# A change to a kernel

A Trainium2 kernel in raw Bass. Each change is traced through the code before it is run; then its result is given, and at the end why.

## The inputs

From the reference program:

~~~python
D_MODEL = 1024
BATCH = 1
SEQ = 256
DEPTH = 4
N_MIXERS = 3
MEM_LEN = 256
BLOCK = 128
ROPE_THETA = 10000.0
NEG = -1e30
LN_EPS = 1e-5
RMS_EPS = 1e-6
A_HEADS = 16
A_KV_HEADS = 4
A_HEAD_DIM = 64
A_WINDOW = 128
LRU_WIDTH = D_MODEL
LRU_BLOCKS = 4
LRU_BLOCK_W = LRU_WIDTH // LRU_BLOCKS
LRU_CONV = 4
LRU_C = 8.0
C_HEADS = 8
C_NOPE = 128
C_ROPE = 64
C_V = 128
C_Q_RANK = 384
C_KV_RANK = 256
X_HEADS = 4
X_HEAD_DIM = D_MODEL // X_HEADS
D_FF = 2816
FFN_CONV = 3
ALPHA = (2.0 * DEPTH) ** 0.25
BETA = (8.0 * DEPTH) ** -0.25
N_A = (DEPTH + 2) // 3
N_B = (DEPTH + 1) // 3
N_C = DEPTH // 3
DEPTH_2 = 2
HEAD_DIM = 64
N_HEADS_TOTAL = D_MODEL // HEAD_DIM
N_MEM_HEADS = 4
N_MIX_HEADS = N_HEADS_TOTAL - N_MEM_HEADS
D_MIX = N_MIX_HEADS * HEAD_DIM
D_MEMQ = N_MEM_HEADS * HEAD_DIM
MEM_TOKENS = 256
CONV_WIDTH = 3
Q_BLOCK = 128
DILATED_BRANCHES = ((128, 1), (512, 4), (2048, 16))
N_MIXERS_2 = 2
N_A_LAYERS = (DEPTH_2 + 1) // 2
N_B_LAYERS = DEPTH_2 // 2
NORM_EPS = 1e-6
def setup_inputs(seed=0):
    out = dict(first_inputs(seed))
    for name, value in second_inputs(seed + 1).items():
        if name != "x":
            out[name + "_2"] = value
    return out
def setup_inputs(seed=0):
    import zlib
    import numpy as np
    out = dict(_drawn_inputs(seed))
    spreads = {}
    factors = {'a_sinks': 4.158,
     'b_conv_b': 6.776,
     'b_b_rgate': 8.0,
     'b_b_igate': 8.0,
     'c_q_norm': 8.0,
     'c_kv_norm': 8.0,
     'f_conv_b': 8.0,
     'norm_mem_2': 4.576,
     'conv_b_2': 2.719}
    for name, (base, spread) in spreads.items():
        noise = np.random.default_rng([zlib.crc32(name.encode()), seed]).standard_normal(out[name].shape)
        drawn = base * np.exp(spread * noise) if base else spread * noise
        out[name] = __import__('jax').numpy.asarray(drawn.astype(out[name].dtype))
    for name, factor in factors.items():
        out[name] = (out[name] * factor).astype(out[name].dtype)
    return out
~~~

## The kernel

This version passes the check below. Parts that the changes do not touch are left out, as marked.

~~~python
from contextlib import ExitStack, contextmanager
import concourse.bass as bass
from concourse import mybir
F32 = mybir.dt.float32
F32R = mybir.dt.float32r
ACT = mybir.ActivationFunctionType
ALU = mybir.AluOpType
AX = mybir.AxisListType.X
P = 128
SEQ = 256
TB = SEQ // P
D = 1024
KT = D // P
DEPTH = 4
DEPTH_2 = 2
ALPHA = (2.0 * DEPTH) ** 0.25
LN_EPS = 1e-5
RMS_EPS = 1e-6
FF = 2816
FT = FF // P
TAPS = 3
A_HEADS, A_KV, HD = 16, 4, 64
C_HEADS, C_NOPE, C_ROPE, C_V, C_QR, C_KVR = 8, 128, 64, 128, 384, 256
X_HEADS, X_HD = 4, 256
LRU_TAPS, LRU_C = 4, 8.0
MIX_HEADS, MEM_HEADS = 12, 4
D_MIX, D_MEMQ = MIX_HEADS * HD, MEM_HEADS * HD
UNIT = 1024
RING = 6
AHEAD = 4
BANK = 512
class Count:
    def __init__(self, prog, name, by=1):
        self.prog, self.by, self.n = prog, by, 0
        self.sem = prog.ctx.enter_context(prog.nc.semaphore(name))
    def up(self, ins):
        ins.then_inc(self.sem, self.by)
        self.n += 1
        return self.now()
    def now(self):
        return (self, self.n, self.prog.loop is not None)
    def at(self, n):
        return (self, n, self.prog.loop is not None)
class Lane:
    def __init__(self, prog, eng, name):
        self.prog, self.eng = prog, eng
        self.done = Count(prog, name)
        self.seen = {}
    def wait(self, *marks):
        for m in marks:
            if isinstance(m, list):
                self.wait(*m)
                continue
            count, n, inside = m
            if n <= 0 and not inside:
                continue
            key = (count, inside)
            if self.seen.get(key, -1) >= n:
                continue
            self.seen[key] = n
            if inside:
                i, per = self.prog.loop
                self.eng.wait_ge(count.sem, i * (per[count] * count.by) + n * count.by)
            else:
                self.eng.wait_ge(count.sem, n * count.by)
    def __call__(self, after, issue):
        self.wait(*after)
        return self.done.up(issue(self.eng))
class Program:
    def __init__(self, nc, ctx):
        self.nc, self.ctx, self.loop = nc, ctx, None
        self.pe = Lane(self, nc.tensor, "pe_done")
        self.act = Lane(self, nc.scalar, "act_done")
        self.dve = Lane(self, nc.vector, "dve_done")
        self.pool = Lane(self, nc.gpsimd, "pool_done")
        self.sp = Lane(self, nc.sync, "sp_done")
        self.lanes = [self.pe, self.act, self.dve, self.pool, self.sp]
    @contextmanager
    def repeat(self, times, per):
        start = {c: c.n for c in per}
        for lane in self.lanes:
            lane.seen = {k: v for k, v in lane.seen.items() if not k[1]}
        with self.nc.Fori(0, times) as i:
            self.loop = (i, per)
            yield i
        self.loop = None
        for c, n in per.items():
            assert c.n - start[c] == n, (c.sem, c.n - start[c], n)
            c.n = start[c] + n * times
        for lane in self.lanes:
            lane.seen = {k: v for k, v in lane.seen.items() if not k[1]}
    def sbuf(self, name, shape, dt=F32):
        return self.ctx.enter_context(self.nc.sbuf_tensor(name, shape, dt))
class Split:
    def __init__(self, prog, name, tiles):
        self.hi = prog.sbuf(name + "_hi", [P, tiles, SEQ], F32R)
        self.lo = prog.sbuf(name + "_lo", [P, tiles, SEQ], F32R)
        self.ready, self.busy = [[]] * tiles, []
class WeightStream:
    def __init__(self, prog, total):
        self.prog, self.total = prog, total
        self.raw = prog.sbuf("w_raw", [P, RING, UNIT])
        self.hi = prog.sbuf("w_hi", [P, RING, UNIT], F32R)
        self.lo = prog.sbuf("w_lo", [P, RING, UNIT], F32R)
        self.landed = [Count(prog, f"w_landed{s}", 16) for s in range(RING)]
        self.hi_done = Count(prog, "w_hi_done")
        self.lo_done = Count(prog, "w_lo_done")
        self.used = Count(prog, "w_used")
        self.next = 0
        self.split_next = 0
        self.hold = None
    def counts(self, units):
        per = {c: units // RING for c in self.landed}
        per.update({self.hi_done: units, self.lo_done: units, self.used: units})
        return per
    def skip(self, units):
        self.next += units
        self.split_next += units
    def split(self):
        v, p = self.split_next, self.prog
        self.split_next += 1
        if v >= self.total and p.loop is None:
            return
        s = v % RING
        p.act.wait(self.landed[s].at(v // RING + 1), self.used.at(v - RING + 1))
        self.hi_done.up(p.nc.scalar.copy(self.hi[:, s, :], self.raw[:, s, :]))
        p.dve.wait(self.hi_done.at(v + 1))
        self.lo_done.up(p.nc.vector.tensor_tensor(
            self.lo[:, s, :], self.raw[:, s, :], self.hi[:, s, :].bitcast(F32), ALU.subtract))
    def catch_up(self):
        last = self.next - 1 + AHEAD
        if self.hold is not None:
            last = min(last, self.hold + RING - 1)
        while self.split_next <= last:
            self.split()
    def take(self, src):
        u, p = self.next, self.prog
        self.next += 1
        s, (_, k, n) = u % RING, src.shape
        p.sp.wait(self.lo_done.at(u - RING + 1))
        self.landed[s].up(p.nc.sync.dma_start(
            self.raw[:, s, 0:k * n].rearrange("p (k n) -> p k n", k=k), src))
        self.catch_up()
        p.pe.wait(self.lo_done.at(u + 1))
        return [t[:, s, 0:k * n].rearrange("p (k n) -> p k n", k=k) for t in (self.hi, self.lo)]
def product(nc, out, stat, mov, first, last):
    nc.tensor.matmul(out, stat[0], mov[0], start=first, stop=False)
    nc.tensor.matmul(out, stat[0], mov[1], start=False, stop=False)
    return nc.tensor.matmul(out, stat[1], mov[0], start=False, stop=last)
def rows(ap, n=P):
    return ap.rearrange("(k p) n -> p k n", p=n)
class Model:
    def __init__(self, nc, ctx, t, total):
# ... lines 154 to 162 left out
        self.psum = ctx.enter_context(nc.psum_tensor("psum", [P, 8, BANK], F32))
# ... lines 164 to 168 left out
        self.xt = Split(p, "xt", KT)
# ... lines 170 to 193 left out
        self.stat = p.sbuf("stat", [P, 2, 4, 4])
# ... lines 195 to 204 left out
    def load(self, dst, src, after=(), count=None):
        if count is None:
            count = self.loads[self.load_turn % len(self.loads)]
            self.load_turn += 1
            self.pool.wait(count.now())
        self.pool.wait(*after)
        with self.nc.allow_non_contiguous_dma(reason="small parameter"):
            ins = self.nc.gpsimd.dma_start(dst, src)
        return count.up(ins)
    def bank(self, wide=False):
        k = self.turn % 8 if wide else 4 + self.turn % 4
        self.turn += 1
        self.pe.wait(*self.bank_free[k])
        return k
# ... lines 219 to 240 left out
        at = 0
# ... lines 242 to 251 left out
    def turn_params(self):
        for src, r, at in self.par_jobs:
            k = self.bank()
            m = self.pe([self.par_loaded, self.consts],
                        lambda e: e.transpose(self.psum[:, k, 0:r], src, self.ident[0:r, 0:r]))
            m = self.act([m], lambda e: e.copy(self.par[:, at:at + r], self.psum[:, k, 0:r]))
            self.bank_free[k] = [m]
        self.par_ready = m
        self.dve.wait(m)
    def cols(self, name, off, n):
        a = self.col[name] + off
        return self.par[:, a:a + n]
    def split_out(self, dst, tiles, src, after=(), scale=None):
        hi, lo = dst.hi[:, tiles, :], dst.lo[:, tiles, :]
        m = self.act([*after, *dst.busy], lambda e: e.copy(hi, src))
        m2 = self.dve([m], lambda e: e.tensor_tensor(lo, src, hi.bitcast(F32), ALU.subtract))
        for j in range(tiles.start, tiles.stop):
            dst.ready[j] = [m2]
        return m2
    def to_features(self, src, ntiles, dst, tile0, after, gain=None, bias=None):
        banks, marks = {}, {}
# ... lines 273 to 310 left out
    def split_scaled(self, dst, f, tiles, nt, m):
        self.fresh_busy[f] = [self.split_out(dst, tiles, self.fresh[:, f, 0:nt, :], [m])]
    def rsqrt(self, src, col, eps, after):
        r = self.norm[:, col:col + 2]
        m = self.dve(after, lambda e: e.tensor_scalar(r, src, eps, None, ALU.add))
        return self.pool([m, self.half_neg], lambda e: e.tensor_tensor(r, r, self.eps_pow[:], ALU.pow))
    def feature_out(self, out, unit, x, x0=0):
        hi, lo = unit
        n = hi.shape[1]
        for k in range(n):
            self.pe.wait(x.ready[x0 + k])
            ins = product(self.nc, out, (hi[:, k, :], lo[:, k, :]),
                          (x.hi[:, x0 + k, :], x.lo[:, x0 + k, :]), k == 0, k == n - 1)
        return ins
    def token_out(self, outs, units, x, ktiles):
        k0 = 0
        for src in units:
# ... lines 328 to 337 left out
        x.busy = [m]
# ... lines 339 to 373 left out
        x.busy = [m]
        return m1
    def project_tokens(self, w, col0, n, x):
        kn = 2 if n > 256 else 4 if n > P else KT
        ks = [self.bank() for _ in range(TB)]
        outs = [self.psum[:, k, 0:n] for k in ks]
        units = [rows(w)[:, j:j + kn, col0:col0 + n] for j in range(0, KT, kn)]
        m = self.token_out(outs, units, x, KT)
        return ks, outs, m
# ... lines 383 to 389 left out
        self.w.hold = self.w.next
        for b in range(TB):
            part_done(b, 0, m)
        units = [self.w.take(src) for src in half(1)]
# ... lines 394 to 404 left out
        self.w.hold = None
        x.busy = [m]
# ... lines 407 to 416 left out
        done = self.dve([m], lambda e: e.tensor_tensor(dst, dst, swap, ALU.add))
        self.swap_busy = [done]
        return m, done
    def turn_half(self, half, ntiles, dst, done):
        m = self.turn_tokens(lambda b, i: self.tok[:, b, half * BANK + i * P:half * BANK + (i + 1) * P],
                             ntiles, dst, [done])
        self.tok_half_busy[half] = self.tok_busy
        return m
    def rotated(self, w, col, n, half, dst, waiting):
        ks, outs, m = self.project_tokens(w, col, n, self.xt)
        for b in range(TB):
            read, done = self.rope(outs[b], n // HD, b, self.tok[:, b, half * BANK:half * BANK + n].rearrange(
                "p (h d) -> p h d", d=HD), [m, *self.tok_half_busy[half]])
            self.bank_free[ks[b]] = [read]
        if waiting is not None:
            self.turn_half(*waiting)
        return (half, n // P, dst, done)
    def turn_tokens(self, src, ntiles, dst, after):
# ... lines 435 to 446 left out
        return m1
    def attend(self, groups, per, score, value, dst, ready, scale=1.0, mask=False, row_add=None,
               sink=None):
        nc = self.nc
# ... lines 451 to 462 left out
        for g in range(len(groups) + 2):
# ... lines 464 to 499 left out
            if scored is not None:
                for i, h in enumerate(heads):
# ... lines 502 to 509 left out
                    m = self.pe.done.up(ins)
                    mt = self.act([m, *pt_busy[s]], lambda v: v.copy(
                        self.pt[:, s, i, 0:width], self.psum[:, k, 0:width]))
                    self.bank_free[k] = [mt]
                scored = (s, heads, tiles, mt)
            current = None
            if g < len(groups):
                s, (heads, tiles) = g % 2, groups[g]
                n = per * TB
                mx, nm, sm, rs = (self.stat[:, s, q, 0:n] for q in range(4))
                sources, es = [], None
                for i, (h, k, m) in enumerate(banks):
                    src = self.psum[:, k, :]
                    if mask:
                        e = self.e[:, s, i, :]
                        if row_add is None:
                            m = self.dve([m], lambda v: v.scalar_tensor_tensor(
                                e[:, 0:width], src[:, 0:width], scale, self.mask[:, 0:width],
                                ALU.mult, ALU.add))
                        else:
                            for b in range(TB):
                                m = self.dve([m], lambda v: v.scalar_tensor_tensor(
# ... lines 532 to 535 left out
                        for b in range(TB):
                            m = self.dve([m] if b == 0 else [], lambda v: v.tensor_reduce(
                                mx[:, TB * i + b:TB * i + b + 1], src[:, keys[b]], AX, ALU.max))
                    else:
                        m = self.dve([m], lambda v: v.tensor_reduce(
                            mx[:, TB * i:TB * i + TB], src.rearrange("p (b n) -> p b n", b=TB), AX, ALU.max))
                    sources.append((src, k))
                if sink is not None:
                    h0 = heads[0] * TB
                    m = self.dve([m], lambda v: v.tensor_tensor(mx, mx, sink[:, h0:h0 + n], ALU.max))
                nm_done = m = self.dve([m], lambda v: v.tensor_scalar(
                    nm, mx, -(1.0 if mask else scale), None, ALU.mult))
                if sink is not None:
                    es = self.small[:, s, 0:n]
                    m = self.dve([m], lambda v: v.tensor_tensor(es, nm, sink[:, h0:h0 + n], ALU.add))
                    self.act([m], lambda v: v.activation(es, es, ACT.Exp))
                for i, (src, k) in enumerate(sources):
                    for b in range(TB):
                        m = self.act([nm_done], lambda v: v.activation(
                            self.e[:, s, i, keys[b]], src[:, keys[b]], ACT.Exp,
                            bias=nm[:, TB * i + b:TB * i + b + 1], scale=1.0 if mask else scale,
                            accum_out=sm[:, TB * i + b:TB * i + b + 1]))
                    if not mask:
# ... lines 559 to 562 left out
    def norm_sink(self, l, k):
        t, busy = self.t, self.row_busy
        ld1 = self.load(self.gain_row[:], t["ln_g"][l, k].partition_broadcast(P), busy)
        ld2 = self.load(self.bias_row[:], t["ln_b"][l, k].partition_broadcast(P))
        self.rows_in = [ld1, ld2]
# ... lines 568 to 570 left out
        def part(b, c, mark):
            cs = slice(c * BANK, (c + 1) * BANK)
            z = self.n_tok[:, b, :]
            if b == TB - 1 and c == 1:
                self.norm_apply(0)
            m = self.dve([mark, *self.x_ready, *self.n_busy], lambda e: e.scalar_tensor_tensor(
                z[:, cs], self.x_tok[:, b, cs], ALPHA, self.psum[:, 2 * b + c, :], ALU.mult, ALU.add))
            self.bank_free[2 * b + c] = [m]
            m = self.dve([m], lambda e: e.bn_stats(stats[:, b, 6 * c:6 * c + 6], z[:, cs]))
            if c == 1:
                m = self.dve([m], lambda e: e.bn_aggr(mv[:, b, :], stats[:, b, :]))
# ... lines 582 to 586 left out
    def norm_apply(self, b):
        m, z, mean, r = self.normed[b]
        self.normed[b] = self.dve([m], lambda e: e.tensor_scalar(z, z, mean, r, ALU.subtract, ALU.mult))
    def norm_finish(self, l, k, last=False):
        idx = l * 3 + k
        self.norm_apply(1)
        done = self.normed[1]
        if not last:
            self.to_features(lambda b, j: self.n_tok[:, b, j * P:(j + 1) * P], KT, self.xt, 0,
                             self.normed, self.cols("ln_g", idx * KT, KT), self.cols("ln_b", idx * KT, KT))
            pe_read = self.pe.done.now()
        for b in range(TB):
            z, x = self.n_tok[:, b, :], self.x_tok[:, b, :]
            m = self.pool([done, *self.rows_in], lambda e: e.tensor_tensor(x, z, self.gain_row[:], ALU.mult))
            m = self.pool([m], lambda e: e.tensor_tensor(x, x, self.bias_row[:], ALU.add))
        self.x_ready = self.row_busy = [m]
        self.n_busy = [m] if last else [m, pe_read]
    def rms(self, src, width, dst, after, col, busy=()):
        before = self.act.done.now()
        squares = self.e[:].rearrange("p a b n -> p (a b n)")
        for b in range(TB):
            m = self.act([*after, before], lambda e: e.activation(
                squares[:, b * D:b * D + width], src(b), ACT.Square,
                accum_out=self.norm[:, col + b:col + b + 1]))
        m = self.dve([m], lambda e: e.tensor_scalar(
            self.norm[:, col:col + 2], self.norm[:, col:col + 2], 1.0 / width, None, ALU.mult))
        r = self.rsqrt(self.norm[:, col:col + 2], col + 2, RMS_EPS, [m])
        for b in range(TB):
            m = self.dve([r, *busy], lambda e: e.tensor_scalar(
                dst(b), src(b), self.norm[:, col + 2 + b:col + 3 + b], None, ALU.mult))
        return m
    def log1p(self, e, s, w, after):
        m = self.dve(after, lambda v: v.tensor_scalar(w, e, 2.0, None, ALU.add))
        m = self.dve([m], lambda v: v.reciprocal(w, w))
        m = self.dve([m], lambda v: v.tensor_tensor(s, e, w, ALU.mult))
        m = self.dve([m], lambda v: v.tensor_tensor(w, s, s, ALU.mult))
        m = self.dve([m], lambda v: v.tensor_scalar(e, w, 1.0 / 15, None, ALU.mult))
        for c in (13, 11, 9, 7, 5, 3):
            m = self.dve([m], lambda v: v.scalar_tensor_tensor(e, e, 1.0 / c, w, ALU.add, ALU.mult))
        m = self.dve([m], lambda v: v.scalar_tensor_tensor(s, e, 1.0, s, ALU.add, ALU.mult))
        return self.dve([m], lambda v: v.tensor_scalar(s, s, 2.0, None, ALU.mult))
    def mem_keys_values(self):
# ... lines 629 to 636 left out
        for c in range(2):
            ks, outs, m = self.project_tokens(t["mem_w_kv"], D + c * BANK, BANK, self.xt)
            for b in range(TB):
                m1 = self.act([m], lambda e: e.copy(self.mem_v[:, b, c * BANK:(c + 1) * BANK], outs[b]))
                self.bank_free[ks[b]] = [m1]
        self.mem_ready = m1
    def load_mask(self, name):
        src = self.t[name]
        self.mask_in = [self.load(self.mask[:, 0:P], src[0:P, 0:P], [self.dve.done.now()]),
                        self.load(self.mask[:, P:P + SEQ], src[P:SEQ, :])]
    def sliding_attention(self, j, part_done):
# ... lines 648 to 650 left out
        m = self.load(self.small[:, 4, 0:A_HEADS], t["a_sinks"][j].partition_broadcast(P))
        sink = self.qrt[:, 0, 0:A_HEADS * TB]
        self.dve([m], lambda e: e.tensor_copy(
            sink.rearrange("p (h b) -> p h b", b=TB),
            self.small[:, 4, 0:A_HEADS].unsqueeze(2).broadcast_to([P, A_HEADS, TB])))
        kw = A_KV * HD
        ks, outs, m = self.project_tokens(w, 2 * BANK, kw, self.xt)
        for b in range(TB):
            keys = self.tok[:, b, 0:2 * kw].rearrange("p (h c d) -> p h c d", c=2, d=HD)
# ... lines 660 to 664 left out
        for c in range(2):
            waiting = self.rotated(w, c * BANK, BANK, 1 - c, self.qt[:, 4 * c:4 * c + 4, :], waiting)
        ks, outs, m = self.project_tokens(w, 2 * BANK + kw, kw, self.xt)
        for b in range(TB):
            m1 = self.act([m], lambda e: e.copy(self.v[:, b, 0:kw], outs[b]))
            self.bank_free[ks[b]] = [m1]
        m = self.turn_half(*waiting)
        self.tok_busy = [self.pe.done.now()]
        def score(h, out):
            p0, n = (h % 2) * HD, h // (A_HEADS // A_KV)
            for b in range(TB):
                o = out(b)
                ins = nc.tensor.matmul(o, self.qt[p0:p0 + HD, h // 2, b * P:(b + 1) * P],
                                       self.kt[p0:p0 + HD, n, 0:o.shape[1]], start=True, stop=True)
            return ins
        def value(h):
            n = h // (A_HEADS // A_KV)
            return [(0, (h % 2) * HD, HD, lambda c: self.v[:, c, n * HD:(n + 1) * HD])]
        self.attend([([2 * g, 2 * g + 1], slice(g, g + 1)) for g in range(A_HEADS // 2)], 2,
                    score, value, self.xt, [m, m1], HD ** -0.5, mask=True, sink=sink)
        self.out_project(t["a_w_o"][j], self.xt, part_done)
    def recurrent_block(self, part_done):
# ... lines 687 to 701 left out
        for j in range(2 * KT):
            k = self.bank()
            out = self.psum[:, k, 0:SEQ]
            unit = self.w.take(rows(w)[:, :, j * P:(j + 1) * P])
            m = self.w.used.up(self.feature_out(out, unit, self.xt))
            if j < KT:
                m = self.act([m], lambda e: e.activation(gate[:, j, :], out, ACT.Gelu_apprx_tanh))
            else:
                i = j - KT
                tap = lambda q: lru(q * KT + i)
# ... lines 712 to 717 left out
            self.bank_free[k] = [m]
        self.xt.busy = [self.w.used.now()]
        self.split_out(self.xt, slice(0, KT), u[:], [m])
        th = self.pt[:].rearrange("p a b (c n) -> p (a b c) n", n=SEQ)
        gates = {}
        for half in range(2):
            for name, dst, bias in (("b_w_rgate", r, b_r), ("b_w_igate", ig, b_i)):
                wg = t[name][0].rearrange("h (k p) n -> p (h k) n", p=P)
                hi, lo = self.w.take(wg[:, 4 * half:4 * half + 4, :])
                for blk in range(2):
                    k = self.bank()
                    out = self.psum[:, k, :].rearrange("p (a n) -> p a n", a=2)
                    for a in range(2):
                        for q in range(2):
                            kt = 4 * half + 2 * blk + q
                            self.pe.wait(self.xt.ready[kt])
                            cs = slice(a * P, (a + 1) * P)
                            ins = product(nc, out[:, a, :], (hi[:, 2 * blk + q, cs], lo[:, 2 * blk + q, cs]),
                                          (self.xt.hi[:, kt, :], self.xt.lo[:, kt, :]), q == 0, q == 1)
                    m = self.w.used.up(ins) if blk == 1 else self.pe.done.up(ins)
                    for a in range(2):
                        jt = 4 * half + 2 * blk + a
# ... lines 740 to 742 left out
            gates[half] = m1
        self.xt.busy = [self.w.used.now()]
        for j in range(KT):
            mt = self.act([gates[1], lam_done], lambda e: e.activation(th[:, j, :], r[:, j, :], ACT.Tanh,
                                                                       scale=pos[:, j:j + 1]))
        halves = [slice(0, KT // 2), slice(KT // 2, KT)]
        roots = []
        for h in halves:
            m = self.dve([gates[1]], lambda e: e.tensor_tensor(ig[:, h, :], ig[:, h, :], u[:, h, :], ALU.mult))
            m = self.dve([mt, m], lambda e: e.tensor_scalar(u[:, h, :], th[:, h, :], 1.0, None, ALU.add))
            m = self.dve([m], lambda e: e.reciprocal(u[:, h, :], u[:, h, :]))
            roots.append(self.dve([m], lambda e: e.tensor_tensor(th[:, h, :], th[:, h, :], u[:, h, :], ALU.mult)))
        for j in range(KT):
            ma = self.act([mt], lambda e: e.activation(r[:, j, :], r[:, j, :], ACT.Exp, scale=neg[:, j:j + 1]))
        roots = [self.act([m], lambda e: e.activation(th[:, h, :], th[:, h, :], ACT.Sqrt, scale=2.0))
                 for h, m in zip(halves, roots)]
        for h, m in zip(halves, roots):
# ... lines 760 to 763 left out
            for q in range(h.start, h.stop, 2):
                qs = slice(q, q + 2)
                m = self.dve([m1], lambda e: e.tensor_tensor(u[:, qs, :], u[:, qs, :], gate[:, qs, :], ALU.mult))
                self.split_out(self.xt, qs, u[:, qs, :], [m])
        self.out_project(t["b_w_o"][0], self.xt, part_done)
    def latent_attention(self, part_done):
# ... lines 770 to 773 left out
        for col, n in ((0, 512), (512, width - 512)):
            ks, outs, m = self.project_tokens(t["c_w_down"][0], col, n, self.xt)
            for b in range(TB):
                m1 = self.act([m, *self.tok_busy], lambda e: e.copy(self.tok[:, b, col:col + n], outs[b]))
                self.bank_free[ks[b]] = [m1]
        self.tok_busy = []
# ... lines 780 to 796 left out
        for g in range(C_HEADS // 2):
# ... lines 798 to 800 left out
            for a in range(2):
                h = 2 * g + a
                hi, lo = self.w.take(wq[:, :, h * hw:(h + 1) * hw])
                self.feature_out(flat[:, a, :], (hi[:, :, 0:C_NOPE], lo[:, :, 0:C_NOPE]), self.xt)
                for b in range(TB):
                    tb = slice(b * P, (b + 1) * P)
                    for q in range(3):
                        ins = product(nc, out[:, b, a * C_ROPE:(a + 1) * C_ROPE],
                                      (self.xt.hi[:, q, tb], self.xt.lo[:, q, tb]),
                                      (hi[:, q, C_NOPE:hw], lo[:, q, C_NOPE:hw]), q == 0, q == 2)
                m = self.w.used.up(ins)
            m1 = self.act([m], lambda e: e.copy(self.qt[:, 2 * g:2 * g + 2, :], flat))
            self.bank_free[kf] = [m1]
            qr = self.tok[:, :, g * P:(g + 1) * P]
# ... lines 815 to 821 left out
        for g in range(C_HEADS // 2):
            hi, lo = self.w.take(wkv[:, :, g * 2 * kvw:(g + 1) * 2 * kvw])
            k = self.bank()
            out = self.psum[:, k, :].rearrange("p (a n) -> p a n", a=2)
            for a in range(2):
                cs = slice(a * kvw, a * kvw + C_NOPE)
                ins = self.feature_out(out[:, a, :], (hi[:, :, cs], lo[:, :, cs]), self.xt, 3)
            m = self.pe.done.up(ins)
            m1 = self.act([m], lambda e: e.copy(self.kt[:, 2 * g:2 * g + 2, :], out))
            self.bank_free[k] = [m1]
            k = self.bank()
            out = self.psum[:, k, :].rearrange("p (b n) -> p b n", b=TB)
            part = lambda a, q: a[:, q, :].rearrange("p (h d) -> p h d", h=2)[:, :, C_NOPE:kvw]
            for b in range(TB):
                tb = slice(b * P, (b + 1) * P)
                for q in range(2):
                    ins = product(nc, out[:, b, :].rearrange("p (h d) -> p h d", h=2),
                                  (self.xt.hi[:, 3 + q, tb], self.xt.lo[:, 3 + q, tb]),
                                  (part(hi, q), part(lo, q)), q == 0, q == 1)
            m = self.w.used.up(ins)
            m1 = self.act([m], lambda e: e.copy(self.v[:, :, g * 2 * C_V:(g + 1) * 2 * C_V], out))
            self.bank_free[k] = [m1]
        self.xt.busy = [m]
        def score(h, out):
            p0 = (h % 2) * C_ROPE
            for b in range(TB):
                tb = slice(b * P, (b + 1) * P)
                o = out(b)
                n = o.shape[1]
                nc.tensor.matmul(o, self.qt[:, h, tb], self.kt[:, h, 0:n], start=True, stop=False)
                ins = nc.tensor.matmul(o, self.qrt[p0:p0 + C_ROPE, h // 2, tb],
                                       self.krt[p0:p0 + C_ROPE, 0:n], start=False, stop=True)
            return ins
        self.attend([([2 * g, 2 * g + 1], slice(2 * g, 2 * g + 2)) for g in range(C_HEADS // 2)], 2, score,
                    lambda h: [(h % 2, 0, C_V, lambda c: self.v[:, c, h * C_V:(h + 1) * C_V])],
                    self.xt, [m1], (C_NOPE + C_ROPE) ** -0.5, mask=True)
        self.out_project(t["c_w_o"][0], self.xt, part_done)
    def cross_attention(self, l, part_done):
        t, nc = self.t, self.nc
        m = self.project_features(t["x_w_q"][l], 0, KT, self.qt, self.xt)
        per_head = X_HD // P
        def score(h, out):
            for b in range(TB):
                for q in range(per_head):
                    ins = nc.tensor.matmul(out(b), self.qt[:, per_head * h + q, b * P:(b + 1) * P],
                                           self.mem_kt[:, per_head * h + q, :],
                                           start=q == 0, stop=q == per_head - 1)
            return ins
        def value(h):
            return [(q, 0, P, (lambda q: lambda c: self.mem_v[:, c, h * X_HD + q * P:h * X_HD + (q + 1) * P])(q))
                    for q in range(per_head)]
        self.attend([([h], slice(per_head * h, per_head * (h + 1))) for h in range(X_HEADS)], 1,
                    score, value, self.xt, [m, self.mem_ready], X_HD ** -0.5)
        self.out_project(t["x_w_o"][l], self.xt, part_done)
    def seed_accumulators(self):
        for k in range(4):
            self.pe.wait(self.zeros_done, *self.bank_free[k])
            self.nc.tensor.matmul(self.psum[:, k, :], self.zeros[:, 0:P], self.zeros[:], start=True,
                                  stop=False, skip_group_check=True)
    def feed_forward(self, up, down, params, silu_half):
        nc, w, psum = self.nc, self.w, self.psum
        up, down = rows(up), rows(down)
        c0 = self.col[params]
        conv, act_out = self.qt, self.kt
        hid = self.hid
        for k in range(4, 8):
            self.pe.wait(*self.bank_free[k])
        V, A = self.dve.done, self.act.done
        v0, a0 = V.n, A.n
        VT, AT = 6, 4
        def conv_tile(m, i):
            s = m % 2
            off = (lambda q: slice(c0 + q, c0 + q + 1)) if i is None else \
                  (lambda q: bass.ds(i * 2 + (c0 + q), 1))
            col = (lambda q: self.par[:, off(q)])
            out = psum[:, 4 + s, :].rearrange("p (a n) -> p a n", a=2)
            self.pe.wait(V.at(v0 + VT * (m - 2) + 4))
            if m == 0:
                out = [out[:, 0, :], psum[:, 6, 0:SEQ]]
                units = [w.take(up[:, :, half * FT * P:half * FT * P + P]) for half in range(2)]
                for k in range(KT):
                    self.pe.wait(self.xt.ready[k])
                    for half, (hi, lo) in enumerate(units):
                        ins = product(nc, out[half], (hi[:, k, :], lo[:, k, :]),
                                      (self.xt.hi[:, k, :], self.xt.lo[:, k, :]), k == 0, k == KT - 1)
                        if k == KT - 1:
                            made = w.used.up(ins)
            else:
                out = [out[:, 0, :], out[:, 1, :]]
                for half in range(2):
                    c = slice((half * FT + m) * P, (half * FT + m + 1) * P) if i is None else \
                        bass.ds(i * (2 * P) + (half * FT + m) * P, P)
                    unit = w.take(up[:, :, c])
                    made = w.used.up(self.feature_out(out[half], unit, self.xt))
            self.act.wait(made, V.at(v0 + VT * (m - 2) + 5))
            for half in range(2):
                t = half * FT + m
                base = self.act([], lambda e: e.activation(
                    conv[:, 2 * s + half, :], out[half], ACT.Identity,
                    scale=col((TAPS - 1) * 2 * FT + t), bias=col(TAPS * 2 * FT + t)))
            self.dve.wait(base)
            order = (silu_half, 1 - silu_half)
            for d in range(1, TAPS):
                for half in order:
                    t = half * FT + m
                    cv = conv[:, 2 * s + half, :]
                    self.dve([V.at(V.n - 1)] if d > 1 else [], lambda e: e.scalar_tensor_tensor(
                        cv[:, d:SEQ], out[half][:, 0:SEQ - d], col((TAPS - 1 - d) * 2 * FT + t),
                        cv[:, d:SEQ], ALU.mult, ALU.add))
            conv_done = V.now()
            sil, prod = act_out[:, s, :], act_out[:, 2 + s, :]
            ms = self.act([V.at(V.n - 1)], lambda e: e.activation(sil, conv[:, 2 * s + silu_half, :], ACT.Silu))
            mp = self.dve([ms, conv_done], lambda e: e.tensor_tensor(
                prod, sil, conv[:, 2 * s + 1 - silu_half, :], ALU.mult))
            hi, lo = hid.hi[:, s, :], hid.lo[:, s, :]
            mh = self.act([mp, made], lambda e: e.copy(hi, prod))
            return self.dve([mh], lambda e: e.tensor_tensor(lo, prod, hi.bitcast(F32), ALU.subtract))
        def down_tile(m, i, last=False):
            s = m % 2
            rowsel = slice(m, m + 1) if i is None else bass.ds(i * 2 + m, 1)
            hi, lo = w.take(down[:, rowsel, :])
            self.pe.wait(V.at(v0 + VT * (m + 1)))
            marks = []
            for b in range(TB):
                if last and b > 0:
                    marks.append(self.pe.done.up(ins))
                tb = slice(b * P, (b + 1) * P)
                for c in range(2):
                    cs = slice(c * BANK, (c + 1) * BANK)
                    mov = (hi[:, 0, cs], lo[:, 0, cs])
                    stat = (hid.hi[:, s, tb], hid.lo[:, s, tb])
                    for q, (x, y) in enumerate(((0, 0), (0, 1), (1, 0))):
                        ins = nc.tensor.matmul(psum[:, 2 * b + c, :], stat[x], mov[y], start=False,
                                               stop=last and q == 2, skip_group_check=True)
            return [*marks, w.used.up(ins)]
        self.act.wait(V.at(v0))
        conv_tile(0, None)
        per = w.counts(RING)
        per.update({V: 2 * VT, A: 2 * AT})
        with self.p.repeat((FT - 2) // 2, per) as i:
            for m in (1, 2):
                conv_tile(m, i)
                down_tile(m - 1, i)
        self.w.skip((FT - 2) // 2 * RING - RING)
        conv_tile(FT - 1, None)
        down_tile(FT - 2, None)
        m = down_tile(FT - 1, None, last=True)
        self.xt.busy = [m[-1]]
        for k in range(4, 8):
            self.bank_free[k] = [V.now()]
        return m
    def norm_to_features(self, src, gain, after):
        m = self.rms(lambda b: src[:, b, :], D, lambda b: self.n_tok[:, b, :], after, 8,
                     self.n_busy)
        self.to_features(lambda b, j: self.n_tok[:, b, j * P:(j + 1) * P], KT, self.xt, 0, [m, m], gain)
        self.n_busy = [self.pe.done.now()]
    def add_part(self, b, c, mark):
        h = self.x_tok[:, b, c * BANK:(c + 1) * BANK]
        m = self.dve([mark, *self.x_ready], lambda e: e.tensor_tensor(h, h, self.psum[:, 2 * b + c, :], ALU.add))
        self.bank_free[2 * b + c] = [m]
        if b == TB - 1 and c == 1:
            self.x_ready = [m]
    def second_memory_norm(self):
        m = self.load(self.tok[:], rows(self.t["mem_2"]), [*self.tok_busy])
        tok = lambda b: self.tok[:, b, :]
        return self.rms(tok, D, tok, [m], 12)
    def second_memory_features(self, l, done):
        self.to_features(lambda b, j: self.tok[:, b, j * P:(j + 1) * P], KT, self.xt, 0, [done, done],
                         self.cols("norms_2", (DEPTH_2 + l) * KT, KT))
        self.tok_busy = [self.pe.done.now()]
    def second_memory(self, l):
        w = self.t["w_mem_kv_2"][l]
        self.project_features(w, 0, D_MEMQ // P, self.mem_kt, self.xt)
        ks, outs, m = self.project_tokens(w, D_MEMQ, D_MEMQ, self.xt)
        for b in range(TB):
            m1 = self.act([m], lambda e: e.copy(self.mem_v[:, b, 0:D_MEMQ], outs[b]))
            self.bank_free[ks[b]] = [m1]
        self.mem_ready = m1
    def small_attention(self, heads, qt, kt, v, tile0, ready, **how):
        nc = self.nc
        extra = how.pop("extra", None)
        def score(h, out):
            p0 = (h % 2) * HD
            for b in range(TB):
                o = out(b)
                ins = nc.tensor.matmul(o, qt[p0:p0 + HD, h // 2, b * P:(b + 1) * P],
                                       kt[p0:p0 + HD, h // 2, 0:o.shape[1]], start=True, stop=extra is None)
                if extra is not None:
                    ins = extra(h, p0, o)
            return ins
        self.attend([([2 * g, 2 * g + 1], slice(tile0 + g, tile0 + g + 1)) for g in range(heads // 2)], 2,
                    score, lambda h: [(0, (h % 2) * HD, HD, lambda c: v[:, c, h * HD:(h + 1) * HD])],
                    self.xt, ready, **how)
    def values_2(self, w, col0):
        for c, n in ((0, BANK), (BANK, D_MIX - BANK)):
            ks, outs, m = self.project_tokens(w, col0 + c, n, self.xt)
            for b in range(TB):
                m1 = self.act([m], lambda e: e.copy(self.v[:, b, c:c + n], outs[b]))
                self.bank_free[ks[b]] = [m1]
        return m1
    def forgetting_attention(self):
# ... lines 1023 to 1030 left out
        self.project_features(w, 0, tiles, self.qt, self.xt, scale=HD ** -0.5)
# ... lines 1032 to 1035 left out
        H = MIX_HEADS
# ... lines 1037 to 1043 left out
        m = self.log1p(ab, s, w8, [m])
        m = self.dve([m, m1], lambda e: e.tensor_tensor(lf, neg, s, ALU.subtract))
        m2 = self.project_features(w, 3 * D_MIX + H, D_MEMQ // P, self.qrt, self.xt)
        k = self.bank()
        self.pe.wait(m, l0, one)
        out = self.psum[:, k, 0:2 * H]
        nc.tensor.matmul(out[:, 0:H], tri, lf[:, 0:H], start=True, stop=True)
        nc.tensor.matmul(out[:, H:2 * H], tri, lf[:, H:2 * H], start=True, stop=False)
        m = self.pe.done.up(nc.tensor.matmul(out[:, H:2 * H], ones, lf[:, 0:H], start=False, stop=True))
        csum = self.norm[:, 8:8 + 2 * H]
        m3 = self.dve([m], lambda e: e.tensor_copy(csum, out))
# ... lines 1055 to 1061 left out
        m = self.turn_tokens(lambda b, i: neg_c[:, b, :], 1, self.krt[:].unsqueeze(1), [m4])
        def minus_c(h, p0, out):
            return nc.tensor.matmul(out, self.ident[p0:p0 + HD, p0 + h:p0 + h + 1].broadcast_to([HD, P]),
                                    self.krt[p0:p0 + HD, 0:out.shape[1]], start=False, stop=True)
        self.small_attention(MIX_HEADS, self.qt, self.kt, self.v, 0, [m, m2], mask=True, extra=minus_c,
                             row_add=lambda h, b: csum[:, b * H + h:b * H + h + 1])
        self.row_busy = [self.pe.done.now()]
    def dilated_attention(self):
        t = self.t
        w = t["w_in_dil_2"][0]
        self.load_mask("c_mask_dilated")
        waiting, half = None, 0
        self.tok_half_busy = [self.tok_busy, self.tok_busy]
        for part, dst in ((0, self.qt), (1, self.kt)):
            for c, n in ((0, BANK), (BANK, D_MIX - BANK)):
                waiting = self.rotated(w, part * D_MIX + c, n, half, dst[:, c // P:(c + n) // P, :], waiting)
                half = 1 - half
        self.values_2(w, 2 * D_MIX)
        self.turn_half(*waiting)
        m = self.project_features(w, 3 * D_MIX, D_MEMQ // P, self.qrt, self.xt)
        self.small_attention(MIX_HEADS, self.qt, self.kt, self.v, 0, [m], scale=HD ** -0.5, mask=True)
    def build(self):
        t, p = self.t, self.p
        self.hid = Split(p, "hid", 2)
        self.mem_keys_values()
        self.turn_params()
        self.to_features(lambda b, j: self.x_tok[:, b, j * P:(j + 1) * P], KT, self.xt, 0, self.x_ready * 2)
        self.x_ready.append(self.pe.done.now())
        kinds = [self.sliding_attention, lambda j, f: self.recurrent_block(f),
                 lambda j, f: self.latent_attention(f)]
        for l in range(DEPTH):
            last = l == DEPTH - 1
            kinds[l % 3](l // 3, self.norm_sink(l, 0))
            self.norm_finish(l, 0)
            self.cross_attention(l, self.norm_sink(l, 1))
            self.seed_accumulators()
            self.norm_finish(l, 1)
            if last:
                mem_tok = self.second_memory_norm()
            sink = self.norm_sink(l, 2)
            m = self.feed_forward(t["f_w_up"][l], t["f_w_down"][l], ("f", l), 0)
            if last:
                self.second_memory_features(0, mem_tok)
            for b in range(TB):
                for c in range(2):
                    sink(b, c, m[b])
            self.norm_finish(l, 2, last)
        for l in range(DEPTH_2):
            self.second_memory(l)
            self.norm_to_features(self.x_tok, self.cols("norms_2", l * KT, KT), self.x_ready)
            if l % 2 == 0:
                self.forgetting_attention()
            else:
                self.dilated_attention()
            self.small_attention(MEM_HEADS, self.qrt, self.mem_kt, self.mem_v, D_MIX // P,
                                 [self.mem_ready], scale=HD ** -0.5)
            self.out_project(t["w_out_2"][l], self.xt, self.add_part)
            self.seed_accumulators()
            self.norm_to_features(self.x_tok, self.cols("norms_2", (2 * DEPTH_2 + l) * KT, KT), self.x_ready)
            if l < DEPTH_2 - 1:
                mem_tok = self.second_memory_norm()
            m = self.feed_forward(t["w_up_2"][l], t["w_down_2"][l], ("g", l), 1)
            if l < DEPTH_2 - 1:
                self.second_memory_features(l + 1, mem_tok)
            for b in range(TB):
                for c in range(2):
                    self.add_part(b, c, m[b])
        m0 = self.load(self.gain_row[:], t["norm_final_2"].partition_broadcast(P), self.row_busy)
        m = self.rms(lambda b: self.x_tok[:, b, :], D, lambda b: self.n_tok[:, b, :], self.x_ready, 8,
                     self.n_busy)
        for b in range(TB):
            z = self.n_tok[:, b, :]
            m1 = self.dve([m, m0], lambda e: e.tensor_tensor(z, z, self.gain_row[:], ALU.mult))
        self.finish(self.n_tok, [m1])
    def finish(self, src, after):
        self.units = self.w.next
        self.sp.wait(*after)
        m = self.stores.up(self.nc.sync.dma_start(rows(self.t["out"]), src[:]))
        self.sp.wait(m)
def two_stacks_kernel(nc, tensors, total_units):
    with ExitStack() as ctx:
        t = dict(tensors)
        for name in ("x", "mem", "mem_2", "out"):
            t[name] = t[name].rearrange("a s d -> (a s) d")
        model = Model(nc, ctx, t, total_units)
        model.build()
        return model.units
_INS = ["x", "mem", "a_w_qkv", "a_sinks", "a_w_o", "b_w_in", "b_conv_w", "b_conv_b", "b_w_rgate",
        "b_b_rgate", "b_w_igate", "b_b_igate", "b_lambda", "b_w_o", "c_w_down", "c_q_norm", "c_kv_norm",
        "c_w_uq", "c_w_ukv", "c_w_o", "mem_w_kv", "x_w_q", "x_w_o", "f_w_up", "f_conv_w", "f_conv_b",
        "f_w_down", "ln_g", "ln_b", "mem_2", "norm_mix_2", "norm_mem_2", "norm_ffn_2", "w_in_fox_2",
        "b_forget_2", "w_in_dil_2", "w_mem_kv_2", "w_out_2", "w_up_2", "conv_w_2", "conv_b_2",
        "w_down_2", "norm_final_2"]
UNITS = 635
def shape_constants():
    import numpy as np
    f = np.float32
    i, j = np.arange(SEQ)[:, None], np.arange(SEQ)[None, :]
    d = i - j
    inv = (f(1.0) / (f(10000.0) ** (np.arange(0, HD, 2, dtype=f) / f(HD)))).astype(f)
    ang = np.arange(SEQ, dtype=f)[:, None] * inv[None, :]
    cos, sin = np.cos(ang).astype(f), np.sin(ang).astype(f)
    neg = f(-1e30)
    count = ((d >= 0) & (d <= 128)).astype(int) + ((d >= 0) & (d % 4 == 0)) + ((d >= 0) & (d % 16 == 0))
    return {
        "c_ident": np.eye(P, dtype=f),
        "c_triangle": np.triu(np.ones((P, P), dtype=f)),
        "c_cos": np.concatenate([cos, cos], 1),
        "c_sin": np.concatenate([-sin, sin], 1),
        "c_mask_window": np.where((d >= 0) & (d < 128), f(0), neg).astype(f),
        "c_mask_causal": np.where(d >= 0, f(0), neg).astype(f),
        "c_mask_dilated": np.where(count > 0, np.log(np.maximum(count, 1)), neg).astype(f),
    }
def kernel(**inputs):
    import numpy as _np
    import concourse.bacc as _bacc
    from concourse import mybir as _mybir
    from concourse.bass_utils import run_bass_kernel_spmd as _run
    nc = _bacc.Bacc("TRN2", target_bir_lowering=False, num_devices=1)
    arrays, tensors = {}, {}
    for name, a in [(n, inputs[n]) for n in _INS] + list(shape_constants().items()):
        a = _np.ascontiguousarray(a)
        arrays[f"in_{name}_dram"] = a
        tensors[name] = nc.dram_tensor(f"in_{name}_dram", a.shape, _mybir.dt.from_np(a.dtype),
                                       kind="ExternalInput").ap()
    tensors["out"] = nc.dram_tensor("out_0_dram", (1, SEQ, D), F32, kind="ExternalOutput").ap()
# ... lines 1188 to 1191 left out
~~~

## The check

Each version is built for the chip and then run in the instruction-level simulator with its race detector on. The run must end, and the outputs must be finite and agree with the reference within bounds. A version can fail by a data race, a semaphore race, a deadlock, NaN or inf, wrong values, a read of memory that it has not written, or a refusal by the build. The simulator fills memory that was never written with NaN and refuses most reads of bytes that still belong to an earlier tile.

## Change 1, to the kernel above

~~~diff
--- before.py
+++ after.py
@@ -895,7 +895,8 @@
                   (lambda q: bass.ds(i * 2 + (c0 + q), 1))
             col = (lambda q: self.par[:, off(q)])
             out = psum[:, 4 + s, :].rearrange("p (a n) -> p a n", a=2)
-            self.pe.wait(V.at(v0 + VT * (m - 2) + 4))
+            if m >= 2:
+                self.pe.wait(V.at(v0 + VT * (m - 2) + 4))
             if m == 0:
                 out = [out[:, 0, :], psum[:, 6, 0:SEQ]]
                 units = [w.take(up[:, :, half * FT * P:half * FT * P + P]) for half in range(2)]
@@ -913,7 +914,10 @@
                         bass.ds(i * (2 * P) + (half * FT + m) * P, P)
                     unit = w.take(up[:, :, c])
                     made = w.used.up(self.feature_out(out[half], unit, self.xt))
-            self.act.wait(made, V.at(v0 + VT * (m - 2) + 5))
+            freed = [down_tile(m - 2, i)] if m >= 2 else []
+            self.act.wait(made)
+            if m >= 2:
+                self.act.wait(V.at(v0 + VT * (m - 2) + 5))
             for half in range(2):
                 t = half * FT + m
                 base = self.act([], lambda e: e.activation(
@@ -934,42 +938,54 @@
             mp = self.dve([ms, conv_done], lambda e: e.tensor_tensor(
                 prod, sil, conv[:, 2 * s + 1 - silu_half, :], ALU.mult))
             hi, lo = hid.hi[:, s, :], hid.lo[:, s, :]
-            mh = self.act([mp, made], lambda e: e.copy(hi, prod))
-            return self.dve([mh], lambda e: e.tensor_tensor(lo, prod, hi.bitcast(F32), ALU.subtract))
-        def down_tile(m, i, last=False):
+            mh = self.act([mp, *freed], lambda e: e.copy(hi, prod))
+            self.dve([mh], lambda e: e.tensor_tensor(lo, prod, hi.bitcast(F32), ALU.subtract))
+        def down_tile(m, i):
             s = m % 2
             rowsel = slice(m, m + 1) if i is None else bass.ds(i * 2 + m, 1)
             hi, lo = w.take(down[:, rowsel, :])
             self.pe.wait(V.at(v0 + VT * (m + 1)))
-            marks = []
             for b in range(TB):
-                if last and b > 0:
-                    marks.append(self.pe.done.up(ins))
-                tb = slice(b * P, (b + 1) * P)
                 for c in range(2):
-                    cs = slice(c * BANK, (c + 1) * BANK)
-                    mov = (hi[:, 0, cs], lo[:, 0, cs])
-                    stat = (hid.hi[:, s, tb], hid.lo[:, s, tb])
-                    for q, (x, y) in enumerate(((0, 0), (0, 1), (1, 0))):
-                        ins = nc.tensor.matmul(psum[:, 2 * b + c, :], stat[x], mov[y], start=False,
-                                               stop=last and q == 2, skip_group_check=True)
-            return [*marks, w.used.up(ins)]
+                    ins = down_part(s, (hi, lo), b, c, False)
+            return w.used.up(ins)
+        def down_part(s, unit, b, c, last):
+            cs, tb = slice(c * BANK, (c + 1) * BANK), slice(b * P, (b + 1) * P)
+            stat = (hid.hi[:, s, tb], hid.lo[:, s, tb])
+            for x, y in ((0, 0), (0, 1), (1, 0)):
+                ins = nc.tensor.matmul(psum[:, 2 * b + c, :], stat[x], unit[y][:, 0, cs], start=False,
+                                       stop=last and x == 1, skip_group_check=True)
+            return ins
         self.act.wait(V.at(v0))
         conv_tile(0, None)
+        conv_tile(1, None)
         per = w.counts(RING)
         per.update({V: 2 * VT, A: 2 * AT})
-        with self.p.repeat((FT - 2) // 2, per) as i:
-            for m in (1, 2):
+        turns = (FT - 4) // 2
+        with self.p.repeat(turns, per) as i:
+            for m in (2, 3):
                 conv_tile(m, i)
-                down_tile(m - 1, i)
-        self.w.skip((FT - 2) // 2 * RING - RING)
+        w.skip((turns - 1) * RING)
+        conv_tile(FT - 2, None)
         conv_tile(FT - 1, None)
-        down_tile(FT - 2, None)
-        m = down_tile(FT - 1, None, last=True)
-        self.xt.busy = [m[-1]]
+        w.hold = w.next
+        units = [w.take(down[:, m:m + 1, :]) for m in (FT - 2, FT - 1)]
+        marks = []
+        for b in range(TB):
+            for c in range(2):
+                for m in (FT - 2, FT - 1):
+                    self.pe.wait(V.at(v0 + VT * (m + 1)))
+                    ins = down_part(m % 2, units[m - FT + 2], b, c, m == FT - 1)
+                    if b == TB - 1 and c == 1:
+                        marks.append(w.used.up(ins))
+                if b < TB - 1 or c == 0:
+                    marks.append(self.pe.done.up(ins))
+        w.hold = None
+        marks = [marks[0:2], [marks[2], marks[4]]]
+        self.xt.busy = [marks[-1][-1]]
         for k in range(4, 8):
             self.bank_free[k] = [V.now()]
-        return m
+        return marks
     def norm_to_features(self, src, gain, after):
         m = self.rms(lambda b: src[:, b, :], D, lambda b: self.n_tok[:, b, :], after, 8,
                      self.n_busy)
@@ -1104,7 +1120,7 @@
                 self.second_memory_features(0, mem_tok)
             for b in range(TB):
                 for c in range(2):
-                    sink(b, c, m[b])
+                    sink(b, c, m[b][c])
             self.norm_finish(l, 2, last)
         for l in range(DEPTH_2):
             self.second_memory(l)
@@ -1125,7 +1141,7 @@
                 self.second_memory_features(l + 1, mem_tok)
             for b in range(TB):
                 for c in range(2):
-                    self.add_part(b, c, m[b])
+                    self.add_part(b, c, m[b][c])
         m0 = self.load(self.gain_row[:], t["norm_final_2"].partition_broadcast(P), self.row_busy)
         m = self.rms(lambda b: self.x_tok[:, b, :], D, lambda b: self.n_tok[:, b, :], self.x_ready, 8,
                      self.n_busy)
~~~

### Trace

1. The hunks, in diff order.
   - PE wait on V before the up products: only for `m >= 2` (banks 4, 5).
   - `down_tile(m - 2, i)` moves inside `conv_tile`, after the up products, giving `freed`. The ACT wait on V is also only for `m >= 2`.
   - `mh` waits `[mp, *freed]` in place of `[mp, made]` (hid.hi, hid.lo slot s).
   - `down_tile` loses `last`; `down_part` issues three matmuls into bank 2b+c.
   - Two convs precede the loop, `turns = (FT - 4) // 2`, the body runs m = 2, 3, and the skip is `(turns - 1) * RING`. The tail takes two units under `w.hold` and sweeps the banks.
   - `marks` becomes 2×2; both callers index `m[b][c]`.

2. Removed waits for m = 0, 1. Could PE overwrite a bank still being read? Targets are banks 4 and 6 (m=0) and 5 (m=1). `for k in range(4, 8): self.pe.wait(*self.bank_free[k])` still precedes everything. On ACT the old values were v0-7 and v0-1, both below the retained `self.act.wait(V.at(v0))`. Old PE readers of qt and kt precede the new up products in PE order. PSUM writes land in issue order, by the Trainium skill's PSUM page, and ACT waits `made` before writing conv. Nothing is lost.

3. Unit arithmetic, FT = 22. Conv 0 and 1 take 4 units. Each loop trip has conv 2: up, up, down 0; conv 3: up, up, down 1. That is 6 = RING, so each slot gets one DMA per trip and `w.counts(RING)` fits. turns = 9, so m runs 2..19 and downs 0..17. One body is traced, so 8·6 = 48 is skipped. Conv 20 with down 18 and conv 21 with down 19 take 6, and the tail takes 2. Total 4+54+6+2 = 66; the old total was 2+60+2+1+1 = 66. UNITS stays consistent.

4. Dynamic indices. Trip 0, m=2: up column `(half*22+2)*128`, params `c0+q` with t = half·22+2, down row 0. Trip 4, m=3: column tile 11, down row 8+1 = 9, which is 11-2. Trip 8, m=3: tile 19, down row 17. All are in range.

5. Loop counts. Each conv gives DVE two calls for d=1, two for d=2, then `mp` and lo: 6. ACT gives two bases, `ms` and `mh`: 4. So `{V: 12, A: 8}` holds. `pe.done` is never raised in the body. Splits: the two early convs bring `split_next` to next+4, so six takes cause six splits, and the assertion in `repeat` holds.

6. V targets. At loop entry V.n = v0+12. Trip 0, m=2 waits v0+4, which is conv 0's last tap; down 0 waits v0+6, conv 0's lo. For m=3 the values are v0+10 and v0+12. Trip 8 adds 96: m=3 gives v0+106 and v0+108, matching conv 17 (v0+102 to v0+108). After the loop V.n = v0+12+108 = v0+120. Conv 20 waits v0+112, conv 18's fourth tap, and down 18 waits v0+114. All of these name work already issued.

7. Can hid slot s be overwritten while down(m-2) reads it? The down is now issued after the up products, so `made` no longer covers it. `mh = self.act([mp, *freed]` does: `freed` is the `used` increment on the last matmul of that down, and matmuls complete in program order. DVE's lo waits `mh`, so hid.lo is covered as well. For m = 0, 1 `freed` is empty; readers from the previous call precede this call's up products, whose `made` ACT has already waited. The mark is created inside the loop, so it carries the trip offset.

8. The conv and act_out slots. `base` overwrites conv slot s after `V.at(v0 + VT * (m - 2) + 5)`, so the product of m-2 has read it. `sil` is covered by the same wait. `prod` is rewritten by DVE after lo(m-1), which waited `mh(m-1)`. Since `mh(m-2)` is earlier on ACT, and `mh(m-1)` waited `mp(m-1)`, which follows lo(m-2) on DVE, both readers of the old prod are done.

9. Deadlock question: does a split placed before `base` wait for something behind it? At take(u) the newest split is v = u+4 and waits `used` count u-1, so units up to u-2.
   - take(up0 of m): u-2 is up1(m-1), already issued on PE.
   - take(up1 of m): u-2 is down(m-3), needing only conv m-3.
   - take(down m-2): u-2 is up0(m), needing V of conv m-2.

   None needs later ACT or DVE work. SP's DMA for u+4 waits only lo_done of units through u-2, queued earlier on DVE. `mh(m)` waits down(m-2), whose weight split was issued at least four takes before, and whose V wait concerns conv m-2. No cycle is present.

10. The tail. Let h = w.next. The first take splits to h+4, the second to min(h+5, h+5). Split h+5 waits `used` h, whose last unit is down 19, already queued. Its DMA is issued later in SP's own stream, but SP needs only lo_done h for it, so ACT's wait can be met. The sweep needs only units h and h+1 and conv 20 and 21, all already issued; V waits are v0+126 and v0+132.

11. `used` order in the tail: at b=1, c=1 the m=20 matmul raises h+1, then m=21 raises h+2. Unit 20 is not read afterwards. Every earlier matmul has completed by then, so a refill of either slot is safe. One engine makes all these increments, in order.

12. Marks: (0,0) gives marks[0], (0,1) marks[1], (1,0) marks[2]; (1,1) gives marks[3] for m=20 and marks[4] for m=21. `[marks[0:2], [marks[2], marks[4]]]` picks the finished sum for every bank. Each marked matmul has one increment. DVE may read bank 0 while PE writes bank 1; these are separate banks, and no later matmul of this call returns to bank 0. `xt.busy` is marks[4], after all xt reads.

13. Arithmetic and legality. Pairs (0,0), (0,1), (1,0) keep the same operands: stat[x], `unit[y][:, 0, cs]` is [128, 512], one bank. `stop=last and x == 1` falls on the third matmul of m=21, as before. `start=False` with `skip_group_check=True` continues the seeded sum.

14. Consumers. `add_part` and the printed lines of `part` wait one mark and read bank 2b+c. The rest of `part` (lines 582 to 586) is left out; the call order over b, c is unchanged. `second_memory_features` still comes between, and `to_features` is partly left out, but its place relative to the accumulators is unchanged.

15. Weighing: no fault was found in counts, slots or waits. The riskiest new access is ACT's write of hid.hi slot s while down(m-2) may still stream it; `mh = self.act([mp, *freed], ...)` closes it. The tail's early split of h+5 is next, closed by SP's independence. The forecast is that the version passes.

Verdict before the run: it passes the check (chance of passing: 93 in 100).

### Result

The version passed the check.

## Why change 1 passed

A near version deadlocked:

~~~text
DeadlockException: Deadlock detected!
simulate(): machine quiescent with 42 timeline(s) still parked — deadlock:
  core 0 I-15263: parked on SemWait { wait: SyncWait { sync_type: semaphore, id: 110, ant_name: Some("w_landed5"), wait_mode: sem_ge_reg, wait_value: None, wait_reg: Some("Activation_tmp_14982") }, receive_overhead_ns: 8 }
  core 0 I-15267: parked on SemWait { wait: SyncWait { sync_type: semaphore, id: 111, ant_name: Some("w_hi_done"), wait_mode: sem_ge_reg, wait_value: None, wait_reg: Some("DVE_tmp_15264") }, receive_overhead_ns: 7 }
[cut]
~~~

From that version to this one:

~~~diff
--- before.py
+++ after.py
@@ -962,8 +962,11 @@
         per = w.counts(RING)
         per.update({V: 2 * VT, A: 2 * AT})
-        with self.p.repeat((FT - 2) // 2, per) as i:
+        turns = (FT - 4) // 2
+        with self.p.repeat(turns, per) as i:
             for m in (2, 3):
                 conv_tile(m, i)
-        self.w.skip((FT - 2) // 2 * RING - RING)
+        w.skip((turns - 1) * RING)
+        conv_tile(FT - 2, None)
+        conv_tile(FT - 1, None)
         w.hold = w.next
         units = [w.take(down[:, m:m + 1, :]) for m in (FT - 2, FT - 1)]
~~~

The fragile place is how far the weight splits run past the loop. `catch_up` splits to `self.next - 1 + AHEAD`, four units beyond the latest take. The guard `if v >= self.total and p.loop is None: return` drops a split of a unit that no take will load, but only outside a loop. The code therefore decides: at least four units must be taken after the last loop trip in the last feed-forward.

Here `turns = (FT - 4) // 2` is 9. `conv_tile(FT - 2, None)`, `conv_tile(FT - 1, None)` and two tail takes leave eight units, so the last loop split is of an existing unit.

The near version made 10 trips, to m = 21, leaving two. With total 635 the tail is 633 and 634. The last trip's takes of 631 and 632 split 635 and 636 in the loop, where the guard does not act. Unit 635 is slot 635 % 6 = 5: ACT parks on `w_landed5`, and DVE behind it on `w_hi_done`, both through register waits, the loop form. That unit number assumes the partly left-out kernel passes `UNITS`. The original kernel was protected by exactly four units after its loop: two of `conv_tile(FT - 1, None)`, two downs.

On a chip. No chip run of this version is shown, and a pass in the simulator leaves that open.

The trace in hindsight. The forecast was right, but no step compared the loop's split lookahead with `total`, the risk the near run shows. Steps 3 and 9 came nearest: 66 units per call is recounted correctly, yet the near version also totals 4 + 60 + 2 = 66, so that count could not tell them apart. Step 10 is false for the last call: "Its DMA is issued later in SP's own stream". There h = 633, so h+5 = 638, past the last unit 634; no DMA follows, and the guard skips the split because the loop has ended. The other numbers recount correctly. Step 14 rested partly on left-out lines of `part` and `to_features`. The pass settles, in the simulator, the doubts on hid overwrite and the tail.

To carry over. When a loop over a prefetching stream is lengthened or its tail shortened, compare the units taken after the loop with the lookahead, especially in the last call, where a guard that acts only outside loops cannot drop excess splits.
